# A change to a kernel

A Trainium2 kernel in raw Bass. Each change is traced through the code before it is run; then its result is given, and at the end why.

## The inputs

From the reference program:

~~~python
D_MODEL = 1024
BATCH = 1
SEQ = 512
DEPTH = 2
N_MEM = 256
EPS = 1e-6
HEAD_DIM = 128
RET_HEADS = D_MODEL // (2 * HEAD_DIM)
RET_DK = HEAD_DIM
RET_DV = HEAD_DIM
RET_CHUNK = 128
ROPE_BASE = 10000.0
HG_HEADS = D_MODEL // (2 * HEAD_DIM)
HG_DK = HEAD_DIM
HG_DV = HEAD_DIM
HG_CHUNK = 64
F_FLOOR = 1e-6
DSA_HEADS = D_MODEL // HEAD_DIM
DSA_HD = HEAD_DIM
DSA_BRANCHES = ((128, 1), (512, 4), (2048, 16))
DSA_BLOCK = 128
REL_BUCKETS = 32
REL_MAX_DIST = 2048
XA_HEADS = 4
XA_HD = D_MODEL // XA_HEADS
D_FF = ((8 * D_MODEL // 3 + 127) // 128) * 128
CONV_W = 3
N_EVEN = (DEPTH + 1) // 2
N_ODD = DEPTH // 2
EV_SIZES = (RET_HEADS * RET_DK, RET_HEADS * RET_DK, RET_HEADS * RET_DV, RET_HEADS * RET_DV,
            HG_HEADS * HG_DK, HG_HEADS * HG_DK, HG_HEADS * HG_DV, HG_HEADS * HG_DV)
EV_IN = sum(EV_SIZES)
EV_OUT = RET_HEADS * RET_DV + HG_HEADS * HG_DV
OD_IN = 3 * DSA_HEADS * DSA_HD
OD_OUT = DSA_HEADS * DSA_HD
HEAD_DIM_2 = 64
D_ATTN = D_MODEL // 2
def setup_inputs(seed=0):
    out = dict(first_inputs(seed))
    for name, value in second_inputs(seed + 1).items():
        if name != "x":
            out[name + "_2"] = value
    return out
def setup_inputs(seed=0):
    import zlib
    import numpy as np
    out = dict(_drawn_inputs(seed))
    spreads = {}
    factors = {'ev_ret_norm_g': 3.48,
     'ev_hg_norm_g': 3.3,
     'od_q_norm_g': 8.0,
     'od_k_norm_g': 8.0,
     'xa_norm_g': 8.0,
     'xa_mem_norm_g': 6.813,
     'xa_q_norm_g': 8.0,
     'xa_k_norm_g': 8.0,
     'ffn_conv_b': 4.454,
     'q_norm_g_2': 21.444,
     'k_norm_g_2': 8.0,
     'norm_ffn_g_2': 3.242,
     'pool_scale_2': 3.101}
    for name, (base, spread) in spreads.items():
        noise = np.random.default_rng([zlib.crc32(name.encode()), seed]).standard_normal(out[name].shape)
        drawn = base * np.exp(spread * noise) if base else spread * noise
        out[name] = jnp.asarray(drawn.astype(out[name].dtype))
    for name, factor in factors.items():
        out[name] = (out[name] * factor).astype(out[name].dtype)
    return out
~~~

## The kernel

This version passes the check below. Parts that the changes do not touch are left out, as marked.

~~~python
import contextlib
import math
import numpy as np
import concourse.bass as bass
from concourse import mybir
F32 = mybir.dt.float32
F32R = mybir.dt.float32r
I32 = mybir.dt.int32
ALU = mybir.AluOpType
ACT = mybir.ActivationFunctionType
AX = mybir.AxisListType
P = 128
S = 512
M = 256
D = 1024
KT = D // P
ST = S // P
FT = 22
EPS = 1e-6
# ... lines 20 to 42 left out
LAG = 3
# ... lines 44 to 89 left out
        self.base, self.off = 0, 0
# ... lines 91 to 101 left out
        self.eng, self.sem = eng, chain_sem
        self.job = Pos()
        self.unit = Pos()
        self.piece = Pos()
        self.ar = Pos()
        self.sq = Pos()
        self.stat = Pos()
        self.bc = Pos()
# ... lines 110 to 112 left out
        self.row = Pos()
# ... lines 114 to 117 left out
        self.pv = Pos()
# ... lines 119 to 129 left out
        before = {k: (pos.base, pos.off) for k, pos in self.all.items()}
# ... lines 131 to 135 left out
        for k, (base, off) in before.items():
# ... lines 137 to 140 left out
def program(nc, a, out, scratch):
    ctx = contextlib.ExitStack()
    with ctx:
        WS_T = 44
        base = (nc.sbuf_base + 31) // 32 * 32
        ws = ctx.enter_context(nc.sbuf_tensor("ws", [P, WS_T, S], F32))
        assert nc.sbuf_base - base == WS_T * S * 4
        wsr = nc.alloc_sbuf_tensor_at("wsr", [P, WS_T, S], F32R, offset=base)
        def sb(name, shape, dt=F32):
            return ctx.enter_context(nc.sbuf_tensor(name, shape, dt))
        def sem(name):
            return ctx.enter_context(nc.semaphore(name))
# ... lines 153 to 158 left out
        sq = sb("sq", [P, 2, 2, S])
# ... lines 160 to 174 left out
        fbc = sb("fbc", [8, 1])
        halves = sb("halves", [P, 2])
        neghalf = sb("neghalf", [P, 1])
        ms = sb("ms", [P, 32])
        rsq = sb("rsq", [P, 32])
        rsb = sb("rsb", [P, 32])
        gqk = sb("gqk", [P, 6])
        lbt = sb("lbt", [P, 24])
# ... lines 183 to 189 stand in the diff
        G = ctx.enter_context(nc.psum_tensor("G", [P, 4, S], F32))
        psS = ctx.enter_context(nc.psum_tensor("psS", [P, 2, S], F32))
        psT = ctx.enter_context(nc.psum_tensor("psT", [P, 2, S], F32))
        st = psS[:, 0, 0:64]
# ... lines 194 to 197 left out
        KX, MV, XQ, XP, XPT = 12, 16, 20, 28, 32
        MEMT, MH, ML = (0, 24), (4, 28), (8, 32)
        XOL, XOH = 0, 36
        OQ, OK, OV, OE, OP, OPT = 0, 8, 16, 24, 32, 36
        FQ, FK, FV, FP, CDEC, FNC, FPT, CX, CB, CC, PX_, PINV, PL = 0, 4, 8, 12, 42, 16, 24, 32, 34, 36, 38, 40, 42
        MG, GATE, MGH, MGL = 8, 16, 24, 32
# ... lines 204 to 211 left out
        at = 0
# ... lines 213 to 217 left out
        memt = [flat(at, 4).rearrange("p (k c) -> p k c", c=M) for at in MEMT]
        kx = flat(KX, 4).rearrange("p (k c) -> p k c", c=M)
# ... lines 220 to 234 left out
        job_done, job_free, piece_done = sem("job_done"), sem("job_free"), sem("piece_done")
        act_read = sem("act_read")
        sq_ready, sq_used = sem("sq_ready"), sem("sq_used")
        ms_ready, rs_ready = sem("ms_ready"), sem("rs_ready")
        cols_ready, rb_ready = sem("cols_ready"), sem("rb_ready")
# ... lines 240 to 242 left out
        s_done, mx_ready, p_exp, p_ready = sem("s_done"), sem("mx_ready"), sem("p_exp"), sem("p_ready")
        t_done, pt_ready = sem("t_done"), sem("pt_ready")
        x_in = [sem("x_in0"), sem("x_in1"), sem("x_in2"), sem("x_in3")]
        par_in, table_in = sem("par_in"), sem("table_in")
        mem_in, e_in, pinv_in = sem("mem_in"), sem("e_in"), sem("pinv_in")
        consts = sem("consts")
# ... lines 249 to 255 stand in the diff
        rs_done, rp_ready = sem("rs_done"), sem("rp_ready")
        mean_done, xc_ready = sem("mean_done"), sem("xc_ready")
        fw_in, fw_ready, f_act, c_ready = sem("fw_in"), sem("fw_ready"), sem("f_act"), sem("c_ready")
# ... lines 259 to 261 left out
        ln_in, ln_ready, scan_ready = sem("ln_in"), sem("ln_ready"), sem("scan_ready")
# ... lines 263 to 332 left out
        def _(pe):
# ... lines 334 to 374 left out
            def stats(kind, m, ntt=ST, npairs=4, st=st, added=None):
                if m == 0:
                    wait(pe, ms_ready, c.stat.v)
                if added is None:
                    pe.wait_ge(sq_ready, c.sq.v + 1)
                else:
                    pe.wait_ge(pair_ready, added)
                for tt in range(ntt):
                    for t in range(2 if added is None else 1):
                        lhs = sq[:, c.sq.p, t, tt * P:tt * P + P]
                        if kind == "all":
                            mm = pe.matmul(st[:, tt:tt + 1], lhs, ones[:, 0:1],
                                           start=(m == 0 and t == 0 and tt == 0),
                                           stop=(m == npairs - 1 and t == 1), skip_group_check=True)
                        elif kind == "pair":
                            col = m * ntt + tt
                            mm = pe.matmul(st[:, col:col + 1], lhs, ones[:, 0:1], start=(t == 0),
                                           stop=(t == 1 or added is not None))
                        elif kind == "tile":
                            col = (2 * m + t) * ntt + tt
                            mm = pe.matmul(st[:, col:col + 1], lhs, ones[:, 0:1], start=True, stop=True)
                        else:
                            col = ((2 * m + t) * ntt + tt) * 2
                            mm = pe.matmul(st[:, col:col + 2], lhs, halves[:, 0:2], start=True, stop=True)
                mm.then_inc(sq_used, 1)
                c.sq.off += 1
                if m == npairs - 1:
                    c.stat.off += 1
# ... lines 403 to 447 left out
            def first_jobs(spread_out=True, halves_in=False):
                def first(k):
# ... lines 450 to 457 left out
                if halves_in:
                    pe.wait_ge(w0_ready, 1)
                    take_job()
                    end_job(two_tiles(h_op, range(KT), operand=first))
                    c.unit.off += 1
                else:
# ... lines 464 to 476 stand in the diff
                        wait(pe, pt_ready, c.row.v + (r - 1))
                        for kt in range(nk(r)):
                            mm = pe.transpose(psT[:, r % 2, kt * P:kt * P + P], probs(r)[:, kt * P:kt * P + P],
                                              ident[:])
                        mm.then_inc(t_done, 1)
# ... lines 482 to 487 stand in the diff
                        if r % (ST * per_job) == ST * per_job - 1:
                            end_job(mm)
                c.row.off += rows
                c.lay.off += 1
            h_op, a_op = (hH, hL), (aH, aL)
            m_ops = [(mH[l], mL[l]) for l in range(2)]
            od_op = (wsr[:, OQ:OQ + KT, :], wsr[:, OK:OK + KT, :])
# ... lines 495 to 517 left out
            def bias_rows(part):
                if part == 0:
                    pe.wait_ge(b33_in, 32)
                    pe.wait_ge(b33_mask, 1)
                    pe.wait_ge(ms_ready, c.stat.v)
# ... lines 523 to 530 left out
            for l in range(2):
# ... lines 532 to 648 left out
                else:
# ... lines 650 to 703 left out
                    def score(r):
# ... lines 705 to 709 left out
                    for s_ in range(32 + PV_LAG):
                        if s_ < 32:
                            wait(pe, mx_ready, c.row.v + (s_ - 1))
                            score(s_).then_inc(s_done, 1)
# ... lines 714 to 723 left out
                        if r >= 0:
                            h, qt = r // ST, r % ST
                            pe.wait_ge(pt_ready, c.row.v + (r + 1))
                            if qt == 0:
                                pe.wait_ge(job_free, values + 2 + 2 * (h // 2))
                                if h > 1:
                                    pe.wait_ge(pv_free, c.pv.v + h - 1)
# ... lines 731 to 741 left out
                for j in range(8):
                    if j < 4:
                        plain(m_ops[l], w=M)
                    else:
                        token_major(m_ops[l], ntt=2)
                    if j == 0:
                        total()
                    if j == 1:
# ... lines 750 to 762 stand in the diff
                        mm = pe.matmul(psS[:, r % 2, 0:M], ws[:, XQ + 2 * h + t, qt * P:qt * P + P],
                                       kx[:, 2 * h + t, :], start=(t == 0), stop=(t == 1))
                    return mm
                def pv(h, qt):
                    for t in range(2):
                        for kt in range(2):
                            mm = pe.matmul(G[:, c.job.p * 2 + t, qt * P:qt * P + P],
# ... lines 770 to 776 stand in the diff
                first_jobs()
                stats("half", 0, npairs=1)
                pe.wait_ge(fw_ready, c.lay.v - 2)
                take_job()
                for k in range(KT):
                    for n, (w, h) in enumerate(((fH, hH), (fH, hL), (fL, hH))):
                        mm = pe.matmul(G[:, c.job.p * 2, :], w[:, k * 8:k * 8 + P], h[:, k, :],
# ... lines 784 to 933 left out
        def _(act):
            c = Counts(act, act_chain)
            activation = nc.scalar.activation
            def split(done=job_done, count=None):
                g = c.unit
                act.wait_ge(raw_in[g.p], (g.base + (g.off - g.p)) * 8 + 16)
                if count is not None:
                    act.wait_ge(done, count)
                activation(wH[:, g.p, :], raw[:, g.p, :], ACT.Copy).then_inc(wh_ready, 1)
                g.off += 1
            def step(read=None, unit=True):
                act.wait_ge(job_done, c.job.v + 1)
                g = G[:, c.job.p * 2:c.job.p * 2 + 2, :]
                if read:
                    read(g)
                c.job.off += 1
                if unit:
                    split(job_done, c.job.v)
            def square(src, w=S):
                wait(act, sq_used, c.sq.v - 1)
                activation(sq[:, c.sq.p, :, 0:w], src, ACT.Square).then_inc(sq_ready, 1)
                c.sq.off += 1
            def store(dst, func):
                def read(g):
                    activation(dst, g, func).then_inc(act_read, 1)
                    c.ar.off += 1
                return read
# ... lines 961 to 963 left out
                    activation(oH[k], src(k) if src else tn[:, k % 2, 0:w], ACT.Copy).then_inc(nh_ready, 1)
                    c.nrm.off += 1
# ... lines 966 to 972 stand in the diff
                for jj in range(4):
                    if pieces:
                        for n in range(2):
                            act.wait_ge(piece_done, c.piece.v + 1)
                            c.piece.off += 1
                            split(piece_done, c.piece.v)
# ... lines 979 to 988 left out
            def attention(rows, nk, probs, exp, copy, out_h, per_job, between=None):
                n_out = 0
                def out():
                    nonlocal n_out
                    step(store(out_h(n_out), ACT.Copy), unit=False)
                    n_out += 1
                for s_ in range(rows + LAG):
                    if s_ < rows:
                        act.wait_ge(mx_ready, c.row.v + (s_ + 1))
                        exp(s_).then_inc(p_exp, 1)
                    r = s_ - LAG
# ... lines 1000 to 1006 stand in the diff
                        out()
                out()
                c.row.off += rows
                c.lay.off += 1
            def exp_plain(r, p_):
                return activation(p_, p_, ACT.Exp, bias=mxt[:, r % 4:r % 4 + 1], accum_out=den[:, r % 4:r % 4 + 1])
            def copy_rows(pt, at=lambda r: (r // ST, r % ST), n=None):
# ... lines 1014 to 1019 left out
            def ffn(l, gain):
                def pair_step(i):
                    act.wait_ge(job_free, c.job.v + 3)
                    if l is not None:
                        for t in range(2):
                            ins = activation(sq[:, 0, t, :], tn[:, t, :], ACT.Identity,
                                             bias=par1[:, l, bass.ds(i * 2 + (P1["cb"][0] + t), 1)],
                                             scale=par1[:, l, bass.ds(i * 2 + (P1["cw"][0] + 2 * FT + t), 1)])
                        ins.then_inc(act_y, 1)
# ... lines 1029 to 1070 left out
            def bias_exps():
# ... lines 1072 to 1078 left out
                act.dma_start(scratch.rearrange("h (p w) -> h p w", w=E_W + 1)[:, :, 0:E_W],
                              bs.unsqueeze(1).to_broadcast([8, P, E_W])).then_inc(bias_out, 16)
# ... lines 1081 to 1083 left out
            for l in range(2):
                if l == 0:
# ... lines 1086 to 1093 left out
                    act.wait_ge(ln_in, 1)
# ... lines 1095 to 1104 left out
                    for h in range(4):
                        activation(ws[:, ZA + h, :], ws[:, CUM + h, :], ACT.Exp)
                        activation(ws[:, ZB + h, :], ws[:, CUM + h, :], ACT.Exp, scale=-1.0).then_inc(he_exp, 1)
# ... lines 1108 to 1110 left out
                    for n in range(24, 32):
                        act.wait_ge(hs_done, n + 1)
                        b, h = psS[:, n % 2, :], n % 4
                        if n < 28:
                            ins = activation(hsx1[:, h], b.rearrange("p (k q) -> p k q", q=P)[:, 0:2, :], ACT.Copy)
# ... lines 1116 to 1121 stand in the diff
                    for m in range(2):
                        c.job.off += 1
                        act.wait_ge(job_free, c.job.v + 2)
                        square(ws[:, OS2 + 2 * m:OS2 + 2 * m + 2, :])
                    heads(h_tiles[4:8])
                else:
# ... lines 1128 to 1133 left out
                    probs = lambda r: ws[:, OP + r % 4, 0:(r % ST + 1) * P]
# ... lines 1135 to 1139 left out
                    def head_out(h):
                        act.wait_ge(pv_done, c.pv.v + h + 1)
                        activation(wsr[:, OQ + h, :], G[:, 1 + 2 * (h % 2), :], ACT.Copy).then_inc(pvh_ready, 1)
                    value_half(0)
                    for s_ in range(32 + LAG):
                        if s_ < 32:
                            act.wait_ge(mx_ready, c.row.v + (s_ + 1))
                            exp_plain(s_, probs(s_)).then_inc(p_exp, 1)
                        r = s_ - LAG
                        if r >= 0:
                            act.wait_ge(t_done, c.row.v + (r + 1))
# ... lines 1151 to 1156 stand in the diff
                            elif s_ == last[3] + 1:
                                value_half(1)
                        if s_ >= 9 and s_ % 4 == 1:
# ... lines 1160 to 1163 left out
                    c.pv.off += 8
                residual(mem=l, begun=l == 1)
                for j in range(8):
                    step((lambda g: square(g[:, :, 0:M], M)) if j < 4 else None)
# ... lines 1168 to 1180 stand in the diff
                act.dma_start(ws[:, PINV:PINV + 2, :], a["pool_inv"].rearrange("p (a b) -> p a b", b=S))\
                    .then_inc(pinv_in, 16)
                act.dma_start(fwr[:], a["units"][bass.ds(l * UNITS_2 + (sum(UNITS_1) + 10), 1)]
                              .rearrange("u p (k c) -> p (u k) c", c=P)[:, 0:KT, 0:8]).then_inc(fw_in, 16)
                step(square)
                step(square)
# ... lines 1187 to 1193 left out
                def half_square(t):
                    act.wait_ge(job_done, c.job.v + 1)
                    if t == 0:
                        wait(act, sq_used, c.sq.v - 1)
                        activation(sq[:, c.sq.p, 0, :], G[:, c.job.p * 2, :], ACT.Square).then_inc(act_read, 1)
                        c.ar.off += 1
                    else:
                        activation(sq[:, c.sq.p, 1, :], G[:, c.job.p * 2, :], ACT.Square).then_inc(sq_ready, 1)
# ... lines 1202 to 1221 left out
                probs = lambda r: ws[:, FP + r % 4, 0:(fox_row(r)[1] + 1) * P]
# ... lines 1223 to 1260 left out
                activation(wsr[:, CC:CC + 2, :], ws[:, CX:CX + 2, :], ACT.Copy).then_inc(cvh_ready, 1)
# ... lines 1262 to 1275 left out
        def _(dve):
            c = Counts(dve, dve_chain)
            V = nc.vector
            def split():
                g = c.unit
                dve.wait_ge(wh_ready, g.v + 1)
                V.tensor_tensor(wL[:, g.p, :], raw[:, g.p, :], wH[:, g.p, :].bitcast(F32), ALU.subtract)\
                    .then_inc(wl_ready, 1)
                g.off += 1
            def step(read=None, unit=True, act_too=False):
                dve.wait_ge(job_done, c.job.v + 1)
                if act_too:
                    dve.wait_ge(act_read, c.ar.v + 1)
                    c.ar.off += 1
                g = G[:, c.job.p * 2:c.job.p * 2 + 2, :]
                if read:
# ... lines 1292 to 1298 stand in the diff
            def store(dst, form=lambda g: g, mul=None):
                def read(g):
                    if mul is None:
                        V.tensor_copy(dst, form(g)).then_inc(job_free, 1)
                    else:
                        V.tensor_scalar(dst, form(g), mul, None, ALU.mult).then_inc(job_free, 1)
                return read
            quarters = lambda g: g.rearrange("p a (b c) -> p (a b) c", c=256)
            def squared(m, read):
                def both(g):
                    dve.wait_ge(sq_ready, c.sq.v + (m + 1))
                    read(g)
                return both
            def rstd(pairs, cols, count):
                c.sq.off += pairs
                dve.wait_ge(sq_used, c.sq.v)
                V.tensor_scalar(ms[:, 0:cols], st[:, 0:cols], 1.0 / count, EPS, ALU.mult, ALU.add).then_inc(ms_ready, 1)
                c.stat.off += 1
                dve.wait_ge(rs_ready, c.stat.v)
            def fold(m):
                a_, b_ = (c.sq.off + m) % 2, (c.sq.off + m + 1) % 2
                if m:
                    dve.wait_ge(sq_ready, c.sq.v + m + 1)
                    if m > 1:
                        dve.wait_ge(sq_used, c.sq.v + m - 1)
                    V.tensor_tensor(sq[:, a_], sq[:, a_], sq[:, b_], ALU.add).then_inc(sq_used, 1)
                if m == 3:
                    dve.wait_ge(sq_used, c.sq.v + 3)
                    V.tensor_tensor(sq[:, a_, 0, :], sq[:, a_, 0, :], sq[:, a_, 1, :], ALU.add).then_inc(sum_ready, 1)
# ... lines 1328 to 1332 left out
            def rstd_raw(pairs, dst, dup, count):
                n = 32 // (4 * dup)
                rows = lambda t: t[:, 0:32].rearrange("p (n c) -> p n c", n=n)
# ... lines 1336 to 1359 left out
                def read(g):
                    for tt in range(ST):
                        ins = V.tensor_scalar(dst[:, tt, :], quarters(g)[:, tt, :], rbc[:, tt * dup:tt * dup + 1],
                                              None, ALU.mult)
                    ins.then_inc(job_free, 1)
                return read
            def scaled(dst):
                def read(g):
                    V.tensor_tensor(dst, g, rb_pair, ALU.mult).then_inc(job_free, 1)
                return read
            def columns(first, n=ST):
                wait(dve, rb_ready, c.bc.v - 1)
                V.tensor_copy(wide[:, c.bc.p, 0:n], rsb[:, first:first + n]).then_inc(cols_ready, 1)
                c.bc.off += 1
# ... lines 1374 to 1378 left out
            def norm(src, gain, w=S, tiles=range(KT)):
                dve.wait_ge(rb_ready, c.bc.v)
# ... lines 1381 to 1386 left out
            def half_step(read, unit=False):
                dve.wait_ge(job_done, c.job.v + 1)
                read(G[:, c.job.p * 2, :]).then_inc(job_free, 1)
# ... lines 1390 to 1392 left out
            def residual(pieces=False, mem=None, gain=None, begun=False):
                for jj in range(4):
# ... lines 1395 to 1397 left out
                    def add(g):
# ... lines 1399 to 1411 left out
                    if mem is not None and jj == 0:
                        split()
                        rstd(4, 2, D)
                        columns(0, 2)
                    else:
                        fold(jj)
# ... lines 1418 to 1424 stand in the diff
                    def tail(g):
                        V.tensor_tensor(out_l(n_out), g, out_h(n_out).bitcast(F32), ALU.subtract).then_inc(job_free, 1)
                    step(tail, unit=False, act_too=True)
                    n_out += 1
                for s_ in range(rows + 2):
                    if s_ < rows:
                        dve.wait_ge(s_done, c.row.v + (s_ + 1))
                        row(s_)
                    r = s_ - 1
                    if 0 <= r < rows:
# ... lines 1435 to 1440 stand in the diff
                out()
                c.row.off += rows
                c.lay.off += 1
            def row_max(r, src):
                return V.tensor_reduce(mxt[:, r % 4:r % 4 + 1], src, AX.X, ALU.max, negate=True)
            def ffn(l, gain, before=None):
                def pair_step(i):
                    step(scaled(tn[:]), unit=False)
                    split()
                    if l is not None:
                        dve.wait_ge(act_y, c.hd.v + 1)
                        for tap, lag in ((1, 1), (0, 2)):
                            for t in range(2):
                                w = par1[:, l, bass.ds(i * 2 + (P1["cw"][0] + tap * FT + t), 1)]
                                ins = V.scalar_tensor_tensor(sq[:, 0, t, lag:S], tn[:, t, 0:S - lag], w,
# ... lines 1456 to 1458 left out
                        ins.then_inc(taps_ready, 1)
# ... lines 1460 to 1465 left out
                    split()
                rstd(4, ST, D)
# ... lines 1468 to 1474 stand in the diff
                if before:
                    before()
# ... lines 1477 to 1487 left out
            def bias_rows(part):
# ... lines 1489 to 1491 left out
                else:
# ... lines 1493 to 1498 left out
                    V.tensor_tensor(bb, bb, bm.unsqueeze(1).to_broadcast([8, 3, E_W]), ALU.subtract).then_inc(bias_sub, 1)
            m4, lb, oml = lbt[:, 12:16], lbt[:, 16:20], lbt[:, 20:24]
            def bounds():
                c.link(V.tensor_tensor(m4, colx("lb", 0, 4), colx("lb", 4, 4), ALU.max))
                c.link(V.tensor_tensor(m4, m4, colx("lb", 8, 4), ALU.max))
                V.tensor_tensor(lbt[:, 0:12].rearrange("p (r h) -> p r h", r=3),
                                colx("lb", 0, 12).rearrange("p (r h) -> p r h", r=3),
                                m4.unsqueeze(1).to_broadcast([P, 3, 4]), ALU.subtract).then_inc(lb_sub, 1)
# ... lines 1507 to 1556 left out
            for l in range(2):
                if l == 0:
                    def rotary(dst):
                        def read(g):
                            p0, p1 = slice(0, 64), slice(64, P)
                            V.tensor_tensor(dst, g, rot_c.unsqueeze(1).to_broadcast([P, 2, S]), ALU.mult)
                            V.tensor_tensor(tn[p0], g[p1], rot_s[p1].unsqueeze(1).to_broadcast([64, 2, S]), ALU.mult)
                            ins = V.tensor_tensor(tn[p1], g[p0], rot_s[p0].unsqueeze(1).to_broadcast([64, 2, S]), ALU.mult)
                            ins.then_inc(job_free, 1)
                            dve.wait_ge(job_free, c.job.v + 3)
                            c.link(V.tensor_tensor(dst, dst, tn[:], ALU.add))
                        return read
                    rb0 = tn[:, 0, :]
                    def by_rb(at):
                        def read(g):
                            V.tensor_tensor(ws[:, at:at + 2, :], g, rb0.unsqueeze(1).to_broadcast([P, 2, S]), ALU.mult)\
                                .then_inc(job_free, 1)
                        return read
                    def forget(jj):
# ... lines 1576 to 1578 left out
                        for t in range(2):
                            h = 2 * jj + t
                            ins = V.tensor_scalar(f2[:, t, :], f2[:, t, :], oml[:, h:h + 1], lb[:, h:h + 1],
# ... lines 1582 to 1585 left out
                    for j in range(12):
# ... lines 1587 to 1600 left out
                            bias_rows(j - 2)
                        if j == 2:
                            bounds()
# ... lines 1604 to 1610 stand in the diff
                        if s_ < 16:
                            h, jb = s_ // 4, s_ % 4
                            w = S - jb * P
# ... lines 1614 to 1619 left out
                    for h in range(4):
                        dve.wait_ge(mean_done, h + 1)
                        V.scalar_tensor_tensor(ws[:, XC + h, :], psS[:, h % 2, :], -1.0 / P, ws[:, OS + h, :],
                                               ALU.mult, ALU.add).then_inc(xc_ready, 1)
                    def head_norm(src, gain, gate, to=None):
                        rstd(2, 16, P)
                        first = c.bc.off
                        columns(0)
                        for h in range(4):
                            if h < 3:
                                columns(4 * h + 4)
                            dve.wait_ge(rb_ready, c.bc.v - (1 if h < 3 else 0))
# ... lines 1632 to 1639 left out
                    for h in range(4):
                        ins = V.tensor_tensor_scan(ws[:, CUM + h, :], ws[:, RST, :], ws[:, CUM + h, :], 0.0,
                                                   ALU.mult, ALU.add)
                    ins.then_inc(scan_ready, 1)
# ... lines 1644 to 1668 left out
                    for lev in range(7):
                        for h in range(4):
# ... lines 1671 to 1677 left out
                            if lev < 6:
                                b = psS[:, n % 2, :].rearrange("p (k q) -> p k q", q=P)
                                d = ws[:, DD + h, :].rearrange("p (k q) -> p k q", q=P)
                                if lev == 0:
                                    ins = V.tensor_tensor(d, b, hmask[:, 0:1, :].to_broadcast([P, 4, P]), ALU.mult)
                                else:
                                    wait(dve, hm_ready, n - 3)
                                    ins = V.copy_predicated(d, hmask[:, lev:lev + 1, :].bitcast(I32)
                                                            .to_broadcast([P, 4, P]), b)
                                ins.then_inc(hm_ready, 1)
# ... lines 1688 to 1696 left out
                else:
                    rstd(4, ST, D)
                    by_token(1)
                    for j in range(9):
                        if j < 4:
                            step(squared(j, store(ws[:, OK + 2 * j:OK + 2 * j + 2, :])))
                        elif j < 8:
                            if j == 4:
                                rstd_raw(4, rsb, 1, P)
                                first = c.bc.off
# ... lines 1707 to 1711 left out
                        if 5 <= j <= 8:
                            dve.wait_ge(rb_ready, c.bc.v)
                            for h in (2 * j - 10, 2 * j - 9):
                                ins = V.tensor_tensor(ws[:, OK + h, :], ws[:, OK + h, :], psT[:, (first + h) % 2, :], ALU.mult)
                            if j < 8:
                                for h in (2 * j - 8, 2 * j - 7):
                                    columns(4 * h)
                            else:
                                ins.then_inc(keys_ready, 1)
# ... lines 1721 to 1727 stand in the diff
                        h, qt = r // ST, r % ST
                        c.link(V.scalar_tensor_tensor(probs(r), psS[:, r % 2, 0:(qt + 1) * P], rsq[:, r:r + 1],
                                                      ws[:, OE + h, (3 - qt) * P:S], ALU.mult, ALU.add))
                        row_max(r, probs(r)).then_inc(mx_ready, 1)
                    def value_half(j, t):
                        def read(g):
                            for tt in (2 * t, 2 * t + 1):
                                ins = V.tensor_scalar(ov[:, tt, j * 256:j * 256 + 256],
                                                      g[:, (tt % 2) * 256:(tt % 2) * 256 + 256], rbc[:, tt:tt + 1],
                                                      None, ALU.mult)
                            return ins
                        half_step(read, unit=t == 1)
                    def head_out(h):
                        dve.wait_ge(pvh_ready, c.pv.v + h + 1)
# ... lines 1742 to 1744 left out
                    for s_ in range(32 + 2):
# ... lines 1746 to 1749 left out
                        if 0 <= r < 32:
                            dve.wait_ge(p_exp, c.row.v + (r + 1))
# ... lines 1752 to 1770 left out
                def add_pair(j, w):
                    dve.wait_ge(sq_ready, c.sq.v + j + 1)
                    s2 = sq[:, (c.sq.off + j) % 2]
                    V.tensor_tensor(s2[:, 0, 0:w], s2[:, 0, 0:w], s2[:, 1, 0:w], ALU.add).then_inc(pair_ready, 1)
                for j in range(8):
# ... lines 1776 to 1780 left out
                    if j < 4:
                        add_pair(j, M)
                    if 1 <= j <= 4:
                        norm(lambda k: x[:, k, :], lambda k: col1(l, "xa", k), tiles=range(2 * j - 2, 2 * j))
# ... lines 1785 to 1813 stand in the diff
                else:
                    ffn(1, lambda k: col2("mix", k), lambda: second_gains(par2[:, 0:1, :], fb[:, 0:1]))
            with c.repeat(2, chain=CHAIN_2, **LAYER) as l:
                rstd(4, ST, D)
                by_token(2)
                columns(0)
                step(squared(0, store(ws[:, FK:FK + 2, :])))
# ... lines 1821 to 1839 left out
                V.tensor_tensor_scan(ws[0:8, CDEC, :], ones[0:8, 0:1].to_broadcast([8, S]), ft(3), 0.0,
                                     ALU.mult, ALU.add).then_inc(c_ready, 1)
                rstd_part_scaled(rsq[:, 0:16])
                dve.wait_ge(rb_ready, c.bc.v)
                V.tensor_tensor(ws[:, FK, :], ws[:, FK, :], psT[:, 0, :], ALU.mult).then_inc(k0_ready, 1)
                column_pairs(8)
                step(tokens(ws[:, FV:FV + 4, 0:256], 2))
                dve.wait_ge(rb_ready, c.bc.v)
# ... lines 1848 to 1854 stand in the diff
                    n = (qt + 1) * P
                    col = ((h // 2) * 4 + qt) * 2 + h % 2
                    if r in (0, 8):
                        dve.wait_ge(c_in[r // 8], (c.lay.v - 2) * 16)
                    c.link(V.scalar_tensor_tensor(probs(r), psS[:, r % 2, 0:n], rsq[:, col:col + 1],
                                                  ws[:, FNC + h, 0:n], ALU.mult, ALU.add))
                    own = ws[:, FP + r % 4, qt * P:n]
                    c.link(V.tensor_tensor(own, own, causal[:], ALU.add))
                    row_max(r, probs(r)).then_inc(mx_ready, 1)
                def half(read, unit=False):
                    dve.wait_ge(job_done, c.job.v + 1)
                    read(G[:, c.job.p * 2, :]).then_inc(job_free, 1)
# ... lines 1867 to 1879 left out
                def half_values(t):
                    def read(g):
                        for i in range(2):
                            tt = 2 * t + i
                            ins = V.tensor_scalar(ws[:, FV + tt, 256:512], g[:, i * 256:i * 256 + 256],
                                                  rbc[:, tt * 2:tt * 2 + 1], None, ALU.mult)
                        return ins
# ... lines 1887 to 1889 left out
                def half_keys(t):
                    k_ = ws[:, FK + 2 + t, :]
                    dve.wait_ge(rb_ready, c.bc.v)
# ... lines 1893 to 1954 left out
                for jj in range(4):
                    def pools(g):
                        dve.wait_ge(act_read, c.ar.v + 1)
                        c.ar.off += 1
                        for t in range(2):
                            ins = V.scalar_tensor_tensor(ws[:, MG + 2 * jj + t, :], g[:, t, :], col2("ps", 2 * jj + t),
# ... lines 1961 to 1965 left out
                for tap, lag in ((2, 0), (1, 1), (0, 2)):
                    for t in range(2):
                        w = col2("cw", tap * 2 + t)
                        if lag == 0:
                            ins = V.tensor_scalar(y[:, t, :], z[:, t, :], w, None, ALU.mult)
                        else:
                            ins = V.scalar_tensor_tensor(y[:, t, lag:S], z[:, t, 0:S - lag], w, y[:, t, lag:S],
# ... lines 1973 to 1979 left out
                def branch(unit):
                    for jj in range(4):
                        def gated(g):
# ... lines 1983 to 1988 left out
                            ins = V.tensor_tensor(o, o, sq[:, c.mg.p], ALU.add)
                            ins.then_inc(mg_ready, 1)
# ... lines 1991 to 2000 left out
        def _(pool):
            c = Counts(pool, pool_chain)
            W = nc.gpsimd
            W.memset(ident[:], 0.0).then_inc(pool_chain, 1)
            c.chain.off += 1
            W.memset(ones[:], 1.0).then_inc(consts, 1)
            W.memset(neghalf[:], -0.5).then_inc(consts, 1)
            pool.wait_ge(pool_chain, 1)
# ... lines 2009 to 2017 stand in the diff
                for k in range(len(oH)):
                    pool.wait_ge(nh_ready, c.nrm.v + 1)
                    W.tensor_tensor(oL[k], src(k) if src else tn[:, k % 2, 0:w], oH[k].bitcast(F32), ALU.subtract).then_inc(nl_ready, 1)
# ... lines 2021 to 2033 left out
            def level_sums():
                pool.wait_ge(tn_ready, c.nrm.v + 4)
                pool.wait_ge(t4_ready, 1)
                for i, half in enumerate((8, 16, 32, 64, 128)):
                    if i:
                        pool.wait_ge(tb_ready, i)
                    pair = sums[half // 2].rearrange("p h (n two) -> p h n two", two=2)
                    W.tensor_tensor(sums[half], pair[:, :, :, 0], pair[:, :, :, 1], ALU.mult).then_inc(tb_ready, 1)
            rstd(rsb, ST)
            for l in range(2):
# ... lines 2044 to 2051 left out
                else:
                    rstd(rsb, 32)
                    rstd(rsq, 32)
# ... lines 2055 to 2061 stand in the diff
                    rstd(rsb, ST)
            c.job.off = sum(JOBS_1)
            c.lay.off = 3
            c.sq.off, c.bc.off, c.row.off, c.piece.off = 0, 0, 0, 0
            with c.repeat(2, chain=CHAIN_P, job=JOBS_2, stat=6, hd=FT // 2, lay=1, mg=8, mh=4):
                rstd(rsb, ST)
                rstd(rsb, 16)
# ... lines 2069 to 2072 left out
                pool.wait_ge(kv_ready, c.lay.v + 1)
# ... lines 2074 to 2085 left out
                W.tensor_tensor(pb[64:P], pb[64:P], u[64:P], ALU.subtract).then_inc(pd_ready, 1)
# ... lines 2087 to 2094 left out
                for jj in range(4):
                    pool.wait_ge(mgh_ready, c.mh.v + 1)
                    W.tensor_tensor(wsr[:, MGL + 2 * jj:MGL + 2 * jj + 2, :], ws[:, MG + 2 * jj:MG + 2 * jj + 2, :],
                                    wsr[:, MGH + 2 * jj:MGH + 2 * jj + 2, :].bitcast(F32), ALU.subtract).then_inc(mgl_ready, 1)
# ... lines 2099 to 2131 left out
        both = np.zeros((P, UNIT), np.float32)
# ... lines 2133 to 2167 left out
~~~

## The check

Each version is built for the chip and then run in the instruction-level simulator with its race detector on. The run must end, and the outputs must be finite and agree with the reference within bounds. A version can fail by a data race, a semaphore race, a deadlock, NaN or inf, wrong values, a read of memory that it has not written, or a refusal by the build. The simulator fills memory that was never written with NaN and refuses most reads of bytes that still belong to an earlier tile.

## Change 1, to the kernel above

~~~diff
--- before.py
+++ after.py
@@ -183,7 +183,7 @@
         mxt = sb("mxt", [P, 4])
         den = sb("den", [P, 4])
         rden = sb("rden", [P, 4])
-        tick = sb("tick", [P, 1])
+        tick = sb("tick", [P, 4])
         fwr = sb("fwr", [P, KT, 8])
         fH = sb("fH", [P, FW], F32R)
         fL = nc.alloc_sbuf_tensor_at("fL", [P, FW], F32R, offset=hmask_at + 4 * P * 4)
@@ -249,7 +249,7 @@
         dve_chain, act_chain, pool_chain = sem("dve_chain"), sem("act_chain"), sem("pool_chain")
         kv_ready, keys_ready = sem("kv_ready"), sem("keys_ready")
         out_done = sem("out_done")
-        pair_ready = sem("pair_ready")
+        pair_ready, last_ready = sem("pair_ready"), sem("last_ready")
         g_in, half_in, w0_round, w0_ready, rot_in = (sem("g_in"), sem("half_in"), sem("w0_round"), sem("w0_ready"),
                                                      sem("rot_in"))
         b_done, b_read = sem("b_done"), sem("b_read")
@@ -464,13 +464,19 @@
                     plain(h_op, operand=first)
                 c.rw.off += 8
                 plain(h_op, operand=second)
-            def attention(rows, nk, probs, score, pv, per_job, scores_read):
+            def attention(rows, nk, probs, score, pv, per_job, scores_read, l, keys_read):
                 pe.wait_ge(kv_ready, c.lay.v + 1)
-                pe.wait_ge(ms_ready, c.stat.v)
+                pe.wait_ge(ms_ready, keys_read + 2)
+                last_query = c.job.v + 2
                 for s_ in range(rows + PV_LAG):
                     if s_ < rows:
+                        if s_ == 12:
+                            pe.wait_ge(last_ready, l + 1)
+                            pe.wait_ge(job_free, last_query)
                         wait(pe, scores_read, c.row.v + (s_ - 1))
                         score(s_).then_inc(s_done, 1)
+                    if s_ == 1:
+                        stats("pair", 3, st=G[:, c.job.p * 2 + 1, :])
                     r = s_ - LAG
                     if 0 <= r < rows:
                         pe.wait_ge(p_ready, c.row.v + (r + 1))
@@ -482,6 +488,8 @@
                     r = s_ - PV_LAG
                     if r >= 0:
                         pe.wait_ge(pt_ready, c.row.v + (r + 1))
+                        if r == 0:
+                            pe.wait_ge(ms_ready, keys_read + 4)
                         if r % (ST * per_job) == 0:
                             take_job()
                         mm = pv(r // ST, r % ST)
@@ -750,13 +758,15 @@
                         spread()
                     if 1 <= j <= 4:
                         stats("pair", j - 1, ntt=2, added=7 * l + j)
+                keys_read = c.stat.v
                 for j in range(4):
                     plain(h_op, operand=normed if j == 0 else None)
                     spread(w=M)
                     if j:
-                        stats("pair", j - 1, added=7 * l + 4 + j)
+                        pe.wait_ge(ms_ready, c.stat.v)
+                        stats("pair", j - 1, npairs=j, st=st if j < 3 else G[:, c.job.p * 2, :],
+                              added=7 * l + 4 + j)
                 c.nrm.off += 8
-                stats("pair", 3)
                 def score(r):
                     h, qt = r // ST, r % ST
                     for t in range(2):
@@ -770,7 +780,7 @@
                                            xv[:, kt, h * 256 + t * P:h * 256 + t * P + P],
                                            xpt[:, h % 2, kt, qt * P:qt * P + P], start=(kt == 0), stop=(kt == 1))
                     return mm
-                attention(16, lambda r: 2, lambda r: ws[:, XP + r % 4, 0:M], score, pv, 1, p_exp)
+                attention(16, lambda r: 2, lambda r: ws[:, XP + r % 4, 0:M], score, pv, 1, p_exp, l, keys_read)
                 residual(xo_op, operand=stored(c.job.off))
                 ffn()
             with c.repeat(2, **LAYER):
@@ -966,7 +976,6 @@
             h_tiles = [hH[:, k, :] for k in range(KT)]
             def residual(pieces=False, mem=None, gain=None, begun=False):
                 if mem is not None:
-                    act.dma_start(memt[mem], a["mem"]).then_inc(mem_in, 16)
                     act.wait_ge(mem_in, 16 * (mem + 1))
                     for m in range(4):
                         square(memt[mem][:, 2 * m:2 * m + 2, :], M)
@@ -1000,7 +1009,7 @@
                     if r >= 0:
                         act.wait_ge(t_done, c.row.v + (r + 1))
                         copy(r).then_inc(pt_ready, 1)
-                    if between and s_ == rows - LAG:
+                    if between and s_ == 3:
                         between()
                     h = (s_ - PV_LAG) // ST - 1
                     if (s_ - PV_LAG) % ST == 0 and h >= 0 and h % per_job == per_job - 1:
@@ -1116,6 +1125,7 @@
                         else:
                             ins = activation(ws[:, SX2 + h, :], b, ACT.Copy)
                         ins.then_inc(hc_ready, 1)
+                    act.dma_start(memt[0], a["mem"]).then_inc(mem_in, 16)
                     step()
                     in_place(GG + 2, ACT.Silu)
                     heads(h_tiles[0:4], src=lambda k: ws[:, RO + k, :])
@@ -1151,6 +1161,8 @@
                             copy(r).then_inc(pt_ready, 1)
                         if s_ == 1:
                             value_half(1)
+                        elif s_ == 20:
+                            act.dma_start(memt[1], a["mem"]).then_inc(mem_in, 16)
                         for last in (FILL_V2, FILL_V3):
                             if s_ == last[1] + 1:
                                 value_half(0)
@@ -1168,13 +1180,15 @@
                     if 1 <= j <= 4:
                         heads(h_tiles[2 * j - 2:2 * j])
                 for j in range(4):
-                    step(square)
+                    step(square, unit=j < 3)
+                    if j == 2:
+                        activation(tick[:, 2 + l:3 + l], neghalf[:], ACT.Exp)
                 xprobs = lambda r: ws[:, XP + r % 4, 0:M]
                 def exp(r):
                     return activation(xprobs(r), psS[:, r % 2, 0:M], ACT.Exp, bias=mxt[:, r % 4:r % 4 + 1],
                                       scale=rsq[:, r:r + 1], accum_out=den[:, r % 4:r % 4 + 1])
                 attention(16, None, xprobs, exp, copy_rows(xpt, n=2),
-                          lambda m: wsr[:, XOH + 2 * m:XOH + 2 * m + 2, :], 1)
+                          lambda m: wsr[:, XOH + 2 * m:XOH + 2 * m + 2, :], 1, lambda: split(job_done, c.job.v))
                 residual(gain=lambda k: col1(l, "ffn", k))
                 ffn(l, (lambda k: col1(1, "mix", k)) if l == 0 else (lambda k: col2("mix", k)))
             with c.repeat(2, chain=2, **LAYER) as l:
@@ -1292,7 +1306,7 @@
                     read(g)
                 else:
                     dve.wait_ge(job_free, c.job.v + 2)
-                    V.memset(tick[:], 0.0).then_inc(job_free, 1)
+                    V.memset(tick[:, 0:1], 0.0).then_inc(job_free, 1)
                 c.job.off += 1
                 if unit:
                     split()
@@ -1418,7 +1432,7 @@
                         split()
                     if mem is not None and jj == 1:
                         norm(lambda k: memt[mem][:, k, :], lambda k: col1(mem, "mem", k), M)
-            def attention(rows, probs, row, out_h, out_l, per_job):
+            def attention(rows, probs, row, out_h, out_l, per_job, between):
                 n_out = 0
                 def out():
                     nonlocal n_out
@@ -1435,6 +1449,7 @@
                         dve.wait_ge(p_exp, c.row.v + (r + 1))
                         c.link(V.reciprocal(rden[:, r % 4:r % 4 + 1], den[:, r % 4:r % 4 + 1]))
                         V.tensor_scalar(probs(r), probs(r), rden[:, r % 4:r % 4 + 1], None, ALU.mult).then_inc(p_ready, 1)
+                    between(s_)
                     h = (s_ - PV_LAG) // ST - 1
                     if (s_ - PV_LAG) % ST == 0 and h >= 0 and h % per_job == per_job - 1:
                         out()
@@ -1468,7 +1483,7 @@
                 columns(0)
                 spread_rms()
                 dve.wait_ge(job_free, c.job.v + 2)
-                V.memset(tick[:], 0.0)
+                V.memset(tick[:, 0:1], 0.0)
                 per_chain = 1 if l is not None else 0
                 with c.repeat(FT // 2, job=2, unit=2, hd=1, chain=per_chain) as i:
                     pair_step(i)
@@ -1604,7 +1619,7 @@
                         elif j == 3:
                             c.link(V.tensor_copy(rb0, psT[:, 0, :]))
                             bias_sums()
-                    V.memset(tick[:], 0.0).then_inc(ln_in, 1)
+                    V.memset(tick[:, 0:1], 0.0).then_inc(ln_in, 1)
                     dve.wait_ge(table_in, 16)
                     n_out = 0
                     for s_ in range(17):
@@ -1721,7 +1736,7 @@
                                 rstd_raw(4, rsq, 1, P)
                     dve.wait_ge(keys_ready, 1)
                     dve.wait_ge(job_free, c.job.v + 2)
-                    V.memset(tick[:], 0.0).then_inc(kv_ready, 1)
+                    V.memset(tick[:, 0:1], 0.0).then_inc(kv_ready, 1)
                     dve.wait_ge(e_in, 16)
                     probs = lambda r: ws[:, OP + r % 4, 0:(r % ST + 1) * P]
                     def row(r):
@@ -1785,29 +1800,55 @@
                 rstd(4, 8, 256)
                 first = c.bc.off
                 columns(0, 2)
-                for j in range(4):
-                    if j < 3:
-                        columns(2 * j + 2, 2)
-                    def queries(g):
+                def queries(j):
+                    def read(g):
                         for t in range(2):
                             ins = V.tensor_scalar(ws[:, XQ + 2 * j + t, :], g[:, t, :],
                                                   gqk[:, 1 + 2 * l + t:2 + 2 * l + t], None, ALU.mult)
                         ins.then_inc(job_free, 1)
-                    step(squared(j, queries))
-                    if j < 3:
-                        add_pair(j, S)
-                    dve.wait_ge(rb_ready, c.bc.v - (1 if j < 3 else 0))
-                    ins = V.tensor_tensor(kx[:, 2 * j:2 * j + 2, :], kx[:, 2 * j:2 * j + 2, :],
-                                          psT[:, (first + j) % 2, 0:M].unsqueeze(1).to_broadcast([P, 2, M]), ALU.mult)
+                    return squared(j, read)
+                def key_scale(j):
+                    return V.tensor_tensor(kx[:, 2 * j:2 * j + 2, :], kx[:, 2 * j:2 * j + 2, :],
+                                           psT[:, (first + j) % 2, 0:M].unsqueeze(1).to_broadcast([P, 2, M]), ALU.mult)
+                def query_norm(j):
+                    dve.wait_ge(sq_used, c.sq.v + j + 1)
+                    at = st if j < 2 else G[:, pv_slot * 2 + j - 2, :]
+                    V.tensor_scalar(ms[:, 4 * j:4 * j + 4], at[:, 4 * j:4 * j + 4], 1.0 / 256, EPS, ALU.mult, ALU.add)\
+                        .then_inc(ms_ready, 1)
+                    c.stat.off += 1
+                norms = c.stat.v
+                pv_slot = c.job.p
+                for j in range(3):
+                    columns(2 * j + 2, 2)
+                    step(queries(j))
+                    add_pair(j, S)
+                    dve.wait_ge(rb_ready, c.bc.v - 1)
+                    ins = key_scale(j)
+                    if j:
+                        query_norm(j - 1)
                 ins.then_inc(kv_ready, 1)
-                rstd(4, 16, 256)
                 xprobs = lambda r: ws[:, XP + r % 4, 0:M]
                 def row(r):
+                    if r % 4 == 0:
+                        dve.wait_ge(rs_ready, norms + r // 4 + 1)
                     c.link(row_max(r, psS[:, r % 2, 0:M]))
                     V.tensor_tensor(mxt[:, r % 4:r % 4 + 1], mxt[:, r % 4:r % 4 + 1], rsq[:, r:r + 1], ALU.mult)\
                         .then_inc(mx_ready, 1)
+                def between(s_):
+                    if s_ == 0:
+                        dve.wait_ge(rb_ready, c.bc.v)
+                        key_scale(3).then_inc(last_ready, 1)
+                    elif s_ == 1:
+                        query_norm(2)
+                    elif s_ == 2:
+                        step(queries(3), unit=False)
+                    elif s_ == 3:
+                        query_norm(3)
+                    elif s_ == 4:
+                        split()
+                        c.sq.off += 4
                 attention(16, xprobs, row, lambda m: wsr[:, XOH + 2 * m:XOH + 2 * m + 2, :],
-                          lambda m: wsr[:, XOL + 2 * m:XOL + 2 * m + 2, :], 1)
+                          lambda m: wsr[:, XOL + 2 * m:XOL + 2 * m + 2, :], 1, between)
                 residual(gain=lambda k: col1(l, "ffn", k))
                 if l == 0:
                     ffn(0, lambda k: col1(1, "mix", k))
@@ -1848,7 +1889,7 @@
                 V.tensor_tensor(ws[:, FK + 1, :], ws[:, FK + 1, :], psT[:, 1, :], ALU.mult).then_inc(keys_ready, 1)
                 dve.wait_ge(job_free, c.job.v + 2)
                 dve.wait_ge(keys_ready, c.lay.v - 1)
-                V.memset(tick[:], 0.0).then_inc(kv_ready, 1)
+                V.memset(tick[:, 0:1], 0.0).then_inc(kv_ready, 1)
                 probs = lambda r: ws[:, FP + r % 4, 0:(fox_row(r)[1] + 1) * P]
                 def row(r):
                     h, qt = fox_row(r)
@@ -2009,9 +2050,9 @@
             W.affine_select(out=ident[:], in_=ident[:], compare_op=ALU.not_equal, fill=1.0, base=0,
                             pattern=[[-1, P]], channel_multiplier=1).then_inc(consts, 1)
             pool.wait_ge(consts, 5)
-            def rstd(dst, cols):
+            def rstd(dst, cols, at=0):
                 pool.wait_ge(ms_ready, c.stat.v + 1)
-                W.tensor_tensor(dst[:, 0:cols], ms[:, 0:cols], neghalf[:].to_broadcast([P, cols]), ALU.pow)\
+                W.tensor_tensor(dst[:, at:at + cols], ms[:, at:at + cols], neghalf[:].to_broadcast([P, cols]), ALU.pow)\
                     .then_inc(rs_ready, 1)
                 c.stat.off += 1
             def tails(oH, oL, w=S, src=None):
@@ -2055,7 +2096,8 @@
                 norm(m_h[l], m_l[l], M)
                 norm()
                 rstd(rsb, 8)
-                rstd(rsq, 16)
+                for j in range(4):
+                    rstd(rsq, ST, ST * j)
                 rstd(rsb, ST)
                 ffn()
                 if l == 0:
~~~

### Trace

1. Hunks in order.
 - `tick` goes from [P,1] to [P,4].
 - A semaphore `last_ready` is added.
 - PE `attention` takes `l, keys_read`, waits `ms_ready` at `keys_read + 2`, waits `last_ready` and `job_free` at trip 12, runs `stats("pair", 3)` into a G bank at trip 1, and waits `keys_read + 4` before the first pv.
 - The PE query loop does one statistic per job, with `st` or a G bank as target.
 - ACT moves both `memt` DMAs earlier, defers one `split`, adds a dummy Exp into `tick`, and `between` runs at trip 3.
 - DVE writes `tick[:, 0:1]`, splits the query rstd into four `query_norm`, and moves `queries(3)`, `key_scale(3)` and a `split` into the attention loop.
 - Pool does four `rstd(rsq, ST, ST*j)`.

2. Statistic counts. Let K be `keys_read`, taken after the key statistics.
 - PE: `npairs=j` makes `m == npairs - 1` at j=1, 2 and 3, and `stats("pair", 3)` has m=3 with npairs=4. That is four steps.
 - DVE: `query_norm` adds one to `c.stat.off` four times, and `norms` is K because it follows `rstd(4, 8, 256)`.
 - Pool: four `rstd`. All three end at K+4, so the following `rstd(4, ST, D)` stays aligned.

3. Columns. PE writes `col = m*4+tt`: 0–3 and 4–7 in `st`, 8–11 in `G[:, p*2]`, 12–15 in `G[:, p*2+1]`. DVE reads `at[:, 4*j:4*j+4]` with `at = G[:, pv_slot*2 + j-2]` for j of 2 and 3. `pv_slot` is taken before four query jobs, PE's `c.job.p` after them, so the parity is equal. `rsq[:, r]` with r=4h+qt matches `ms` column 4j+tt.

4. Does PE write bank psS 0 while DVE reads it?
 - Statistic 0 waits `ms_ready` K (keys read). Statistic 1 waits K+1, given by `query_norm(0)` at DVE trip j=1. `score(0)` overwrites the bank only after K+2, given by `query_norm(1)`.
 - The added `pe.wait_ge(ms_ready, c.stat.v)` and `keys_read + 2` close this.

5. Does statistic 2 land in a G bank still being read? After jobs 0–3 the next slot is that of jobs 0 and 2. `added=7*l+7` waits for `add_pair(2)`, which DVE issues after `queries(2)`, and PE has also waited K+2 from the later `query_norm(1)`. The VectorE queue is strict FIFO by the Trainium skill's page on PSUM, and `queries` signals from its last instruction alone. ACT's square of that slot precedes through `squared` on `sq_ready`. Statistic 3 goes to the second bank of the slot, not the one `query_norm(2)` reads. Pv waits K+4 before `take_job`, so both banks have been read.

6. Is there a cycle in the query loop?
 - PE j=1: job 1, spread, statistic 0 after `add_pair(0)`.
 - DVE j=1: `queries(1)`, `add_pair(1)`, `key_scale(1)`, `query_norm(0)` on statistic 0.
 - PE j=2 needs K+1: already given. Job 3 needs slot 1 freed by `queries(1)`. PE j=3 needs K+2 from the end of DVE j=2, which needs job 2, spread 2 and statistic 1, all earlier on PE. No cycle.

7. First attention trips.
 - PE 0: `score(0)`. DVE 0: `row(0)` waits `rs_ready` norms+1 (Pool's first part), then `key_scale(3)` after `rb_ready` (spread 3 was issued at PE j=3).
 - PE 1: `score(1)`, then statistic 3 on `sq_ready` from ACT's fourth square, which precedes its `exp(0)`.
 - DVE 1: `query_norm(2)`; DVE 2: `queries(3)`, job 3 done; DVE 3: `query_norm(3)` on the fourth `sq_used`.
 - ACT 3: `exp(3)`, `copy(0)`, then `split`. DVE 4: `split` on `wh_ready`.
 - Row 4 needs norms+2, row 8 norms+3 (DVE trip 1), row 12 norms+4 (trip 3). PE's first pv comes no earlier than trip 3 because it waits a copy; its K+4 depends only on `s_done` 4, already issued. Everything advances.

8. Does the first transpose overwrite the psT bank `key_scale(3)` reads? Transpose 0 waits `p_ready` of row 0, issued at DVE trip 1, after `between(0)`. Closed by the queue order and that wait.

9. Do scores for head 3 read unfinished data? At `s_ == 12` PE waits `last_ready` l+1 and `job_free` at `c.job.v + 2`. ACT's `c.job.off += 1` followed by `wait_ge(job_free, c.job.v + 2)` shows that this value means the last counted job is free. So `queries(3)` is done. Heads 0–2 are covered by `kv_ready` on `key_scale(2)`, attached to that instruction although `query_norm(1)` is issued after it.

10. Overwrites of `ms` and `rsq`: parts are disjoint columns; the next `rstd` on DVE follows the wait for norms+4 at row 12. `c.sq.off += 4` at trip 4 follows all uses of the old base, and precedes the residual's `fold`.

11. Split counts. ACT and DVE both skip one unit at job 3 and take one at trips 3 and 4. ACT's `c.job.v` has not moved by trip 3, since `out` cannot come before trip PV_LAG+4. wH is therefore overwritten after job 3, as the count says. No weights are needed by PE inside the attention.

12. Dummy Exp: reads `neghalf`, memset by Pool before `pool.wait_ge(consts, 5)`, and Pool's `rs_ready` leads through DVE and PE to ACT long before. It writes columns 2 or 3 of `tick`; DVE writes only column 0; nothing reads them. Growth of 12 bytes per partition is small.

13. `memt[1]`, slots 24–27, holds `OE` heads 0–3. Does the DMA overwrite it early? At ACT trip 20 `mx_ready` for row 20 has been awaited, and rows 0–15 are the only readers of those heads. `OPT`=36, `OP`=32 and `OV`=16–23 do not overlap. Closed by `act.wait_ge(mx_ready, c.row.v + (s_ + 1))`. ACT waits 16 before it issues the second DMA, so `mem_in` counts are not mixed.

14. `memt[0]`, slots 0–3, is now loaded after the `hs_done` 32 waits but before the gate step, `in_place`, the heads from `RO` and the squares of `OS2`. Which layer-0 names sit at slots 0–3 is in left-out lines; no printed line shows a later user. The same holds for any other caller of the changed `attention` functions.

15. Weighing: counts, banks and waits of the reordered norm all close. The riskiest visible access is statistics 2 and 3 in the pv slot, closed by `pe.wait_ge(ms_ready, keys_read + 4)`. The unseen layout for `memt[0]` is the remaining doubt. The forecast is that the version passes.

Verdict before the run: it passes the check (chance of passing: 75 in 100).

### Result

The version passed the check. It also gave the right result on a Trainium2 chip.

## Why change 1 passed

A near version failed with a data race:

~~~text
PsumBankConflict: PSUM bank conflict (core 0): DVE READ(psT) and the earlier PE WRITE(psT) both use PSUM bank 6, partitions 0-31, and nothing orders them: the earlier instruction is PE instruction #2074 and engine DVE is only synchronized with PE instructions through #2070.
Prior Instruction I-2612 :  PE Matmult out=[dt.float32@psT_set+128:[[1024, 128], [1, 128]]] in=[dt.float32@ident_set:[[128, 128], [1, 128]], dt.float32@ws_set+14464:[[22528, 128], [1, 128]]] start_tensor_calc=True stop_tensor_calc=True is_transpose=True tile_size=(128, 128) tile_position=(0, 0)  update:S[t_done]++1
[cut]
~~~

From that version to this one:

~~~diff
--- before.py
+++ after.py
@@ -468,8 +468,10 @@
                 pe.wait_ge(kv_ready, c.lay.v + 1)
                 pe.wait_ge(ms_ready, keys_read + 2)
+                last_query = c.job.v + 2
                 for s_ in range(rows + PV_LAG):
                     if s_ < rows:
                         if s_ == 12:
                             pe.wait_ge(last_ready, l + 1)
+                            pe.wait_ge(job_free, last_query)
                         wait(pe, scores_read, c.row.v + (s_ - 1))
                         score(s_).then_inc(s_done, 1)
@@ -1834,10 +1836,11 @@
                         .then_inc(mx_ready, 1)
                 def between(s_):
-                    if s_ == 1:
+                    if s_ == 0:
+                        dve.wait_ge(rb_ready, c.bc.v)
+                        key_scale(3).then_inc(last_ready, 1)
+                    elif s_ == 1:
                         query_norm(2)
                     elif s_ == 2:
                         step(queries(3), unit=False)
-                        dve.wait_ge(rb_ready, c.bc.v)
-                        key_scale(3).then_inc(last_ready, 1)
                     elif s_ == 3:
                         query_norm(3)
~~~

The easiest place to break is `psT`. `key_scale(3)` reads the spread in `psT[:, (first + j) % 2, 0:M]`, and the attention's transposes write `psT[:, r % 2, ...]` in the same two banks. Transpose 0 waits `pe.wait_ge(p_ready, c.row.v + (r + 1))`, which DVE first increments in trip 1. Here `key_scale(3)` stands in `between(0)`, ahead of that increment on the VectorE queue, which the Trainium skill's PSUM page calls strict FIFO.

In the near version it stood at `s_ == 2`, behind the `p_ready` increments of rows 0 and 1, so transpose 0 could write while DVE still had to read. The message names bank 6 and a PE write at `psT_set+128` from `ws_set+14464`. That is 28·512+128, so slot `XP`, `r % 4` = 0, kt = 1: likely row 0. The DVE read, likely `key_scale(3)`, is not named beyond `READ(psT)`.

The move cost `last_ready` an order. `last_ready` used to follow `queries(3)` on DVE and now precedes it, so it no longer covers head 3's queries; `pe.wait_ge(job_free, last_query)` does. `last_query` is fixed before the attention's own jobs move the count. Leaving that wait out was not run. The rule that two engines must be ordered on a bank comes from the message and the PSUM page.

The trace in hindsight. Step 8 decided it: it names the `psT` overwrite and closes it by the row 0 `p_ready` and `between(0)`. Step 9 closes the companion risk with `job_free`. Step 15 instead ranked the statistics in the pv slot as riskiest.

Step 7 is false in "its K+4 depends only on `s_done` 4": by DVE trip 3 the queue has also waited `p_exp` at `c.row.v + 3`, `job_done` for job 3 and `sq_used` at `c.sq.v + 4`. All of these are supplied by work issued earlier, so its no-cycle finding stands.

Step 14 rested on left-out lines: the layer-0 users of slots 0–3 and other `attention` callers. The simulator pass settles them for the simulator, and the correct chip result adds evidence for the chip.

To carry over. When a read of a PSUM bank is delayed into a loop that reuses that bank, place it before the first increment that releases the next writer, or make that writer wait for the read as well, as pv here waits `keys_read + 4`. Then recheck what its own semaphore used to order, since moving it can drop that order.
